# A change to a kernel

A Trainium2 kernel in Tile. Each change is traced through the code before it is run; then its result is given, and at the end why.

## The reference

~~~python
import jax, jax.numpy as jnp
from jax import lax
import numpy as np
D_MODEL = 2048
BATCH = 1
SEQ = 512
DEPTH = 1
CHUNK = 64
Q_BLOCK = 128
D_MIX = D_MODEL
HGRN_WIDTH = D_MIX // 2
HGRN_DK = 128
HGRN_HEADS = HGRN_WIDTH // HGRN_DK
HGRN_DV = HGRN_WIDTH // HGRN_HEADS
FOX_WIDTH = D_MIX - HGRN_WIDTH
FOX_HEAD_DIM = 128
FOX_HEADS = FOX_WIDTH // FOX_HEAD_DIM
D_FF = ((8 * D_MODEL // 3 + 255) // 256) * 256
CONV_WIDTH = 3
EPS = 1e-6
FOX_GATE_BIAS_OFFSET = 2.0
IN_SIZES = (HGRN_HEADS * HGRN_DK, HGRN_HEADS * HGRN_DK, HGRN_WIDTH, HGRN_WIDTH,
            FOX_WIDTH, FOX_WIDTH, FOX_WIDTH, FOX_HEADS)
D_IN = sum(IN_SIZES)
kernel_name = "hymba_hgrn2_fox_convffn_block"
def rmsnorm(x, gain):
    x32 = x.astype(jnp.float32)
    y = x32 * lax.rsqrt(jnp.mean(x32 * x32, axis=-1, keepdims=True) + EPS) * gain.astype(jnp.float32)
    return y.astype(x.dtype)
def gla_chunkwise(q, k, v, logf):
    B, H, L, DK = q.shape
    DV = v.shape[-1]
    N = L // CHUNK
    r = lambda t: t.reshape(B, H, N, CHUNK, t.shape[-1])
    q, k, v, logf = r(q), r(k), r(v), r(logf)
    b = jnp.cumsum(logf, axis=-2)
    b_last = b[..., -1:, :]
    q_dec = q * jnp.exp(b)
    k_dec = k * jnp.exp(-b)
    k_end = k * jnp.exp(b_last - b)
    mask = jnp.tril(jnp.ones((CHUNK, CHUNK), dtype=bool))
    attn = jnp.einsum('bhnck,bhnsk->bhncs', q_dec, k_dec)
    attn = jnp.where(mask, attn, 0.0)
    o_intra = jnp.einsum('bhncs,bhnsv->bhncv', attn, v)
    chunk_decay = jnp.exp(b_last[..., 0, :])
    def step(S, xs):
        qd, ke, vv, dc = xs
        o = jnp.einsum('bhck,bhkv->bhcv', qd, S)
        S = dc[..., None] * S + jnp.einsum('bhck,bhcv->bhkv', ke, vv)
        return S, o
    xs = (jnp.moveaxis(q_dec, 2, 0), jnp.moveaxis(k_end, 2, 0),
          jnp.moveaxis(v, 2, 0), jnp.moveaxis(chunk_decay, 2, 0))
    S0 = jnp.zeros((B, H, DK, DV), jnp.float32)
    _, o_inter = lax.scan(step, S0, xs)
    o = o_intra + jnp.moveaxis(o_inter, 0, 2)
    return o.reshape(B, H, L, DV)
def hgrn2_mixer(q, f_logit, inp, g, lb, norm_gain):
    B, L, _ = q.shape
    dt = q.dtype
    heads = lambda t, d: t.reshape(B, L, HGRN_HEADS, d).transpose(0, 2, 1, 3).astype(jnp.float32)
    qh = heads(q, HGRN_DK) * (HGRN_DK ** -0.5)
    zh = heads(f_logit, HGRN_DK)
    vh = heads(inp, HGRN_DV)
    lbh = lb.astype(jnp.float32).reshape(HGRN_HEADS, HGRN_DK)[None, :, None, :]
    f = lbh + (1.0 - lbh) * jax.nn.sigmoid(zh)
    kh = 1.0 - f
    o = gla_chunkwise(qh, kh, vh, jnp.log(f))
    o = o * lax.rsqrt(jnp.mean(o * o, axis=-1, keepdims=True) + EPS) * norm_gain.astype(jnp.float32)
    o = o * jax.nn.silu(heads(g, HGRN_DV))
    return o.transpose(0, 2, 1, 3).reshape(B, L, HGRN_WIDTH).astype(dt)
def fox_mixer(q, k, v, f_logit, gate_bias):
    B, L, _ = q.shape
    dt = q.dtype
    heads = lambda t: t.reshape(B, L, FOX_HEADS, FOX_HEAD_DIM).transpose(0, 2, 1, 3)
    qh, kh, vh = heads(q), heads(k), heads(v)
    logf = jax.nn.log_sigmoid(f_logit.astype(jnp.float32) + gate_bias.astype(jnp.float32))
    c = jnp.cumsum(logf, axis=1).transpose(0, 2, 1)
    scale = FOX_HEAD_DIM ** -0.5
    kpos = jnp.arange(L)
    def one_block(blk):
        start = blk * Q_BLOCK
        qb = lax.dynamic_slice_in_dim(qh, start, Q_BLOCK, axis=2)
        cb = lax.dynamic_slice_in_dim(c, start, Q_BLOCK, axis=2)
        s = jnp.einsum('bhqd,bhkd->bhqk', qb, kh).astype(jnp.float32) * scale
        s = s + cb[..., :, None] - c[..., None, :]
        qpos = start + jnp.arange(Q_BLOCK)
        s = jnp.where(kpos[None, :] <= qpos[:, None], s, -jnp.inf)
        p = jax.nn.softmax(s, axis=-1)
        return jnp.einsum('bhqk,bhkd->bhqd', p.astype(vh.dtype), vh)
    out = lax.map(one_block, jnp.arange(L // Q_BLOCK))
    out = out.transpose(1, 0, 3, 2, 4).reshape(B, L, FOX_WIDTH)
    return out.astype(dt)
def conv_ffn(h, w_gate, w_up, conv_w, conv_b, w_down):
    L = h.shape[1]
    a = h @ w_gate
    a_pad = jnp.pad(a, ((0, 0), (CONV_WIDTH - 1, 0), (0, 0)))
    a = sum(conv_w[j] * a_pad[:, j:j + L] for j in range(CONV_WIDTH)) + conv_b
    return (jax.nn.silu(a) * (h @ w_up)) @ w_down
def setup_inputs(seed: int = 0) -> dict:
    key = jax.random.key(seed)
    ks = jax.random.split(key, 16)
    nrm = lambda k, shape, s: jax.random.normal(k, shape, jnp.float32) * s
    return {
        'x': nrm(ks[0], (BATCH, SEQ, D_MODEL), 1.0),
        'norm1_gain': 1.0 + nrm(ks[1], (DEPTH, D_MODEL), 0.02),
        'w_in': nrm(ks[2], (DEPTH, D_MODEL, D_IN), D_MODEL ** -0.5),
        'hgrn_lb_param': nrm(ks[3], (DEPTH + 1, HGRN_HEADS * HGRN_DK), 0.5),
        'hgrn_norm_gain': 1.0 + nrm(ks[4], (DEPTH, HGRN_DV), 0.02),
        'fox_gate_bias': FOX_GATE_BIAS_OFFSET + nrm(ks[5], (DEPTH, FOX_HEADS), 0.1),
        'w_out': nrm(ks[6], (DEPTH, D_MIX, D_MODEL), D_MIX ** -0.5),
        'norm2_gain': 1.0 + nrm(ks[7], (DEPTH, D_MODEL), 0.02),
        'w_ffn_gate': nrm(ks[8], (DEPTH, D_MODEL, D_FF), D_MODEL ** -0.5),
        'w_ffn_up': nrm(ks[9], (DEPTH, D_MODEL, D_FF), D_MODEL ** -0.5),
        'ffn_conv_w': nrm(ks[10], (DEPTH, CONV_WIDTH, D_FF), CONV_WIDTH ** -0.5),
        'ffn_conv_b': nrm(ks[11], (DEPTH, D_FF), 0.02),
        'w_ffn_down': nrm(ks[12], (DEPTH, D_FF, D_MODEL), D_FF ** -0.5),
        'final_norm_gain': 1.0 + nrm(ks[13], (D_MODEL,), 0.02),
    }
def reference(x, norm1_gain, w_in, hgrn_lb_param, hgrn_norm_gain, fox_gate_bias, w_out,
              norm2_gain, w_ffn_gate, w_ffn_up, ffn_conv_w, ffn_conv_b, w_ffn_down,
              final_norm_gain):
    split_points = [int(v) for v in np.cumsum(IN_SIZES)[:-1]]
    lb_all = jnp.cumsum(jax.nn.softmax(hgrn_lb_param.astype(jnp.float32), axis=0), axis=0)
    for l in range(DEPTH):
        h = rmsnorm(x, norm1_gain[l])
        proj = h @ w_in[l]
        q_a, f_a, i_a, g_a, q_b, k_b, v_b, f_b = jnp.split(proj, split_points, axis=-1)
        o_a = hgrn2_mixer(q_a, f_a, i_a, g_a, lb_all[l], hgrn_norm_gain[l])
        o_b = fox_mixer(q_b, k_b, v_b, f_b, fox_gate_bias[l])
        x = x + jnp.concatenate([o_a, o_b], axis=-1) @ w_out[l]
        h = rmsnorm(x, norm2_gain[l])
        x = x + conv_ffn(h, w_ffn_gate[l], w_ffn_up[l], ffn_conv_w[l], ffn_conv_b[l], w_ffn_down[l])
    return rmsnorm(x, final_norm_gain)
_drawn_inputs = setup_inputs
def setup_inputs(seed=0):
    import zlib
    import numpy as np
    out = dict(_drawn_inputs(seed))
    spreads = {}
    factors = {'norm1_gain': 2.73,
     'hgrn_norm_gain': 6.597,
     'fox_gate_bias': 3.868,
     'norm2_gain': 4.107,
     'ffn_conv_b': 6.111,
     'final_norm_gain': 2.776}
    for name, (base, spread) in spreads.items():
        noise = np.random.default_rng([zlib.crc32(name.encode()), seed]).standard_normal(out[name].shape)
        drawn = base * np.exp(spread * noise) if base else spread * noise
        out[name] = __import__('jax').numpy.asarray(drawn.astype(out[name].dtype))
    for name, factor in factors.items():
        out[name] = (out[name] * factor).astype(out[name].dtype)
    return out
~~~

## The kernel

This version passes the check below.

~~~python
from contextlib import ExitStack
import concourse.bass as bass
import concourse.tile as tile
from concourse import mybir
from concourse._compat import with_exitstack
from concourse.masks import make_identity
F32 = mybir.dt.float32
F32R = mybir.dt.float32r
I32 = mybir.dt.int32
AF = mybir.ActivationFunctionType
ALU = mybir.AluOpType
AX = mybir.AxisListType
P = 128
T = 512
D = 2048
KT = D // P
NH = 8
FF = 5632
NF = FF // P
GF = 11
NG = NF // GF
EPS = 1e-6
SCALE = 128.0**-0.5
NEG = -1.0e30
RAW = 1024
PIECE = 512
C_G1, C_G2, C_G3 = 0, 16, 32
C_LB = 48
C_HG = 64
C_CW = 65
C_CB = C_CW + 3 * NF
C_FB = C_CB + NF
N_C = C_FB + 1
@with_exitstack
def tile_hymba_block(ctx: ExitStack, tc: tile.TileContext, xT, wst, wfb, consts, out):
    nc = tc.nc
    v, s, pe, gp = nc.vector, nc.scalar, nc.tensor, nc.gpsimd
    cp = ctx.enter_context(tc.tile_pool(name="cp", bufs=1))
    pa = ctx.enter_context(tc.tile_pool(name="pa", bufs=32))
    po = ctx.enter_context(tc.tile_pool(name="po", bufs=34))
    px = ctx.enter_context(tc.tile_pool(name="px", bufs=16))
    wr = ctx.enter_context(tc.tile_pool(name="wr", bufs=3))
    wp = ctx.enter_context(tc.tile_pool(name="wp", bufs=4))
    sm = ctx.enter_context(tc.tile_pool(name="sm", bufs=2))
    mm = ctx.enter_context(tc.tile_pool(name="mm", bufs=4, space=bass.MemoryType.PSUM))
    mx = ctx.enter_context(tc.tile_pool(name="mx", bufs=4, space=bass.MemoryType.PSUM))
    def A():
        return pa.tile([P, T], F32R, name="at", tag="a")
    def O(dt=F32, shape=(P, T)):
        return po.tile(list(shape), dt, name="ot", tag="o")
    def X():
        return px.tile([P, T], F32, name="xt", tag="x")
    def MM():
        return mm.tile([P, T], F32, name="mmt", tag="mm")
    def MX():
        return mx.tile([P, T], F32, name="mxt", tag="mx")
    def f32(ap):
        return ap.bitcast(F32)
    con = cp.tile([P, N_C], F32, name="con")
    gp.dma_start(out=con, in_=consts)
    ident = cp.tile([P, P], F32, name="ident")
    make_identity(nc, ident)
    ones = cp.tile([P, P], F32, name="ones")
    gp.memset(ones, 1.0)
    onesd = cp.tile([P, P], F32, name="onesd")
    gp.memset(onesd, 1.0 / P)
    epst = cp.tile([P, 1], F32, name="epst")
    gp.memset(epst, EPS)
    causal = cp.tile([P, P], F32, name="causal")
    gp.memset(causal, 1.0)
    gp.affine_select(out=causal, in_=causal, compare_op=ALU.is_ge, fill=0.0, base=0,
                     pattern=[[1, P]], channel_multiplier=-1)
    cmask = cp.tile([P, P], F32, name="cmask")
    gp.memset(cmask, 0.0)
    gp.affine_select(out=cmask, in_=cmask, compare_op=ALU.is_ge, fill=NEG, base=0,
                     pattern=[[-1, P]], channel_multiplier=1)
    class Stream:
        def __init__(self):
            self.n = 0
            self.parts = {}
        def block(self):
            n = self.n
            self.n += 1
            piece, off = divmod(n * P, PIECE)
            if piece not in self.parts:
                r, roff = divmod(piece * PIECE, RAW)
                if roff == 0:
                    self.raw = wr.tile([P, RAW], F32, name="raw", tag="raw")
                    nc.sync.dma_start(out=self.raw, in_=wst[r])
                hi = wp.tile([P, PIECE], F32R, name="whi", tag="whi")
                lo = wp.tile([P, PIECE], F32R, name="wlo", tag="wlo")
                src = self.raw[:, roff:roff + PIECE]
                s.activation(hi, src, AF.Copy)
                v.tensor_tensor(lo, src, f32(hi), op=ALU.subtract)
                self.parts = {piece: (hi, lo)}
            hi, lo = self.parts[piece]
            return hi, lo, off
    ws = Stream()
    def unit(ps, ks, hs, first=True, last=True):
        for i, k in enumerate(ks):
            hi, lo, off = ws.block()
            a = hi[:, off:off + P]
            b = lo[:, off:off + P]
            xh, xl = hs[k]
            pe.matmul(ps, lhsT=a, rhs=xh, start=(first and i == 0), stop=False)
            pe.matmul(ps, lhsT=a, rhs=xl, start=False, stop=False)
            pe.matmul(ps, lhsT=b, rhs=xh, start=False, stop=(last and i == len(ks) - 1))
    def split_scaled(src, g):
        hi, lo = A(), A()
        s.activation(hi, src, AF.Copy, scale=g)
        v.scalar_tensor_tensor(lo, src, g, f32(hi), op0=ALU.mult, op1=ALU.subtract)
        return hi, lo
    def square_acc(acc, src, first):
        if first:
            s.activation(acc, src, AF.Square)
        else:
            sq = sm.tile([P, T], F32, name="sq", tag="sq")
            s.activation(sq, src, AF.Square)
            v.tensor_tensor(acc, acc, sq, op=ALU.add)
    def rms_stats(acc):
        st = MX()
        for i in range(4):
            pe.matmul(st[:, i:i + 1], lhsT=acc[:, i * P:(i + 1) * P], rhs=ones[:, 0:1], start=True, stop=True)
        va = sm.tile([P, 4], F32, name="va")
        v.tensor_scalar(va, st[:, 0:4], 1.0 / D, EPS, op0=ALU.mult, op1=ALU.add)
        sd = sm.tile([P, 4], F32, name="sd")
        s.activation(sd, va, AF.Sqrt)
        r0 = sm.tile([P, 4], F32, name="r0")
        v.reciprocal(r0, sd)
        t0 = sm.tile([P, 4], F32, name="t0")
        v.tensor_tensor(t0, r0, r0, op=ALU.mult)
        v.tensor_tensor(t0, t0, va, op=ALU.mult)
        v.tensor_scalar(t0, t0, -0.5, 1.5, op0=ALU.mult, op1=ALU.add)
        rt = sm.tile([P, 4], F32, name="rt", tag="rt")
        v.tensor_tensor(rt, r0, t0, op=ALU.mult)
        dg = sm.tile([P, T], F32, name="dg", tag="sq")
        for i in range(4):
            v.tensor_scalar_mul(dg[:, i * P:(i + 1) * P], ident, rt[:, i:i + 1])
        bc = MX()
        pe.matmul(bc, lhsT=ones, rhs=dg, start=True, stop=True)
        return rt, bc
    xs, hs = [], []
    for k in range(KT):
        xk = X()
        nc.sync.dma_start(out=xk, in_=xT[k * P:(k + 1) * P, :])
        xs.append(xk)
        hs.append(split_scaled(xk, con[:, C_G1 + k:C_G1 + k + 1]))
    def v_unit():
        pss = [MM() for _ in range(4)]
        for k in range(KT):
            blocks = [ws.block() for _ in range(4)]
            hi, lo, _ = blocks[0]
            xh, xl = hs[k]
            for i in range(4):
                ts = slice(i * P, (i + 1) * P)
                pe.matmul(pss[i], lhsT=xh[:, ts], rhs=hi, start=(k == 0), stop=False)
                pe.matmul(pss[i], lhsT=xl[:, ts], rhs=hi, start=False, stop=False)
                pe.matmul(pss[i], lhsT=xh[:, ts], rhs=lo, start=False, stop=(k == KT - 1))
        return pss
    def v_out(pss):
        vt = []
        for i in range(4):
            t = X()
            s.activation(t, pss[i], AF.Copy, scale=rt1[:, i:i + 1])
            vt.append(t)
        return vt
    pss0 = v_unit()
    acc1 = O()
    for k in range(KT):
        square_acc(acc1, xs[k], k == 0)
    rt1, bc1 = rms_stats(acc1)
    rt1k = cp.tile([P, 4], F32, name="rt1k")
    v.tensor_copy(rt1k, rt1)
    rt1 = rt1k
    R = cp.tile([P, T], F32, name="R", tag="R")
    s.activation(R, bc1, AF.Copy)
    vts = v_out(pss0)
    lbp = con[:, C_LB:C_LB + 16].rearrange("p (r h) -> p r h", r=2)
    lmx = cp.tile([P, NH], F32, name="lmx")
    v.tensor_tensor(lmx, lbp[:, 0, :], lbp[:, 1, :], op=ALU.max)
    le = cp.tile([P, 2, NH], F32, name="le")
    for r in range(2):
        v.tensor_tensor(le[:, r, :], lbp[:, r, :], lmx, op=ALU.subtract)
    s.activation(le, le, AF.Exp)
    v.tensor_tensor(lmx, le[:, 0, :], le[:, 1, :], op=ALU.add)
    v.reciprocal(lmx, lmx)
    lb = cp.tile([P, NH], F32, name="lb")
    v.tensor_tensor(lb, le[:, 0, :], lmx, op=ALU.mult)
    lc = cp.tile([P, NH], F32, name="lc")
    v.tensor_tensor(lc, le[:, 1, :], lmx, op=ALU.mult)
    nlc = cp.tile([P, NH], F32, name="nlc")
    v.tensor_scalar_mul(nlc, lc, -1.0)
    fst = O()
    gp.memset(fst, 0.0)
    scl = {}
    for nm in ("qm", "qi", "km", "ke"):
        scl[nm] = [cp.tile([P, 4, 2], F32, name=f"s{nm}{b}") for b in range(2)]
        for b in range(2):
            gp.memset(scl[nm][b], 1.0)
    oo = []
    def hgrn(h, vt):
        hd = h % 4
        vs = slice(hd * P, (hd + 1) * P)
        pz = MM()
        unit(pz, range(KT), hs)
        z = O()
        v.tensor_tensor(z, pz, R, op=ALU.mult)
        s.activation(z, z, AF.Sigmoid)
        f = O()
        v.tensor_scalar(f, z, lc[:, h:h + 1], lb[:, h:h + 1], op0=ALU.mult, op1=ALU.add)
        v.tensor_scalar(z, z, nlc[:, h:h + 1], lc[:, h:h + 1], op0=ALU.mult, op1=ALU.add)
        fv = f.rearrange("p (c t) -> p c t", t=64)
        fs = fst.rearrange("p (c t) -> p c t", t=64)
        v.tensor_copy(fs[:, :, 0:1], fv[:, :, 0:1])
        v.memset(fv[:, :, 0:1], 0.0)
        e = O()
        v.tensor_tensor_scan(e, f, fst, 0.0, op0=ALU.mult, op1=ALU.add)
        ei = O()
        for b in range(2):
            v.reciprocal(ei[:, b * 256:(b + 1) * 256], e[:, b * 256:(b + 1) * 256])
        ev = e.rearrange("p (c b t) -> p c b t", b=2, t=64)
        eiv = ei.rearrange("p (c b t) -> p c b t", b=2, t=64)
        sq, si, sk, se = (scl[n][h % 2] for n in ("qm", "qi", "km", "ke"))
        v.tensor_copy(sq[:, :, 0:1], eiv[:, :, 0, 63:64])
        v.tensor_copy(si[:, :, 1:2], ev[:, :, 0, 63:64])
        v.tensor_copy(sk[:, :, 0:1], ev[:, :, 0, 63:64])
        v.tensor_tensor(se[:, :, 0:1], ev[:, :, 0, 63:64], ev[:, :, 1, 63:64], op=ALU.mult)
        v.tensor_copy(se[:, :, 1:2], ev[:, :, 1, 63:64])
        v.tensor_tensor(z, z, ei, op=ALU.mult)
        def scaled(src, sc):
            t = O()
            v.tensor_tensor(t.rearrange("p (c b t) -> p c b t", b=2, t=64),
                            src.rearrange("p (c b t) -> p c b t", b=2, t=64),
                            sc.unsqueeze(3).broadcast_to([P, 4, 2, 64]), op=ALU.mult)
            return t
        ke = scaled(z, se)
        km = scaled(z, sk)
        pt = MX()
        for c in range(4):
            pe.transpose(pt[:, c * P:(c + 1) * P], ke[:, c * P:(c + 1) * P], ident)
        ket = O()
        s.activation(ket, pt, AF.Copy)
        pq = MM()
        unit(pq, range(KT), hs)
        q = O()
        v.scalar_tensor_tensor(q, pq, SCALE, R, op0=ALU.mult, op1=ALU.mult)
        v.tensor_tensor(q, q, e, op=ALU.mult)
        qm = scaled(q, sq)
        qi = scaled(q, si)
        pat = MX()
        for c in range(4):
            c0 = c * P
            pe.matmul(pat[0:64, c0:c0 + P], lhsT=km[:, c0:c0 + 64], rhs=qm[:, c0:c0 + P], start=True, stop=True)
            pe.matmul(pat[64:128, c0 + 64:c0 + P], lhsT=km[:, c0 + 64:c0 + P], rhs=qm[:, c0 + 64:c0 + P],
                      start=True, stop=True)
        at = O()
        gp.memset(at, 0.0)
        av = at.rearrange("p (c t) -> p c t", t=P)
        pv = pat.rearrange("p (c t) -> p c t", t=P)
        ci = causal.bitcast(I32)
        v.copy_predicated(av[0:64], ci[0:64].unsqueeze(1).broadcast_to([64, 4, P]), pv[0:64])
        v.copy_predicated(av[64:128, :, 64:128],
                          ci[64:128, 64:128].unsqueeze(1).broadcast_to([64, 4, 64]), pv[64:128, :, 64:128])
        psu = MX()
        for c in range(3):
            pe.matmul(psu[:, c * P:(c + 1) * P], lhsT=ket[:, c * P:(c + 1) * P], rhs=vt[c][:, vs],
                      start=True, stop=True)
        S = O()
        s.activation(S[:, 0:P], psu[:, 0:P], AF.Copy)
        for c in range(1, 3):
            v.scalar_tensor_tensor(S[:, c * P:(c + 1) * P], S[:, (c - 1) * P:c * P], se[:, c, 0:1],
                                   psu[:, c * P:(c + 1) * P], op0=ALU.mult, op1=ALU.add)
        pout = MX()
        for c in range(4):
            cs = slice(c * P, (c + 1) * P)
            pe.matmul(pout[:, cs], lhsT=vt[c][:, vs], rhs=at[:, cs], start=True, stop=(c == 0))
            if c:
                pe.matmul(pout[:, cs], lhsT=S[:, (c - 1) * P:c * P], rhs=qi[:, cs], start=False, stop=True)
        osq = O()
        s.activation(osq, pout, AF.Square)
        pms = MX()
        pe.matmul(pms, lhsT=onesd, rhs=osq, start=True, stop=True)
        rs = O()
        s.activation(rs, pms, AF.Sqrt, bias=epst)
        for b in range(2):
            v.reciprocal(rs[:, b * 256:(b + 1) * 256], rs[:, b * 256:(b + 1) * 256])
        o = O()
        v.scalar_tensor_tensor(o, pout, con[:, C_HG:C_HG + 1], rs, op0=ALU.mult, op1=ALU.mult)
        pg = MM()
        unit(pg, range(KT), hs)
        g = O()
        v.tensor_tensor(g, pg, R, op=ALU.mult)
        sg = O()
        s.activation(sg, g, AF.Sigmoid)
        v.tensor_tensor(g, g, sg, op=ALU.mult)
        v.tensor_tensor(o, o, g, op=ALU.mult)
        oo.append(o)
    for h in range(4):
        hgrn(h, vts)
    vts = v_out(v_unit())
    for h in range(4, 8):
        hgrn(h, vts)
    wf = cp.tile([P, KT, NH], F32, name="wf")
    gp.dma_start(out=wf, in_=wfb)
    wfh = cp.tile([P, KT, NH], F32R, name="wfh")
    s.activation(wfh, wf, AF.Copy)
    wfl = cp.tile([P, KT, NH], F32R, name="wfl")
    v.tensor_tensor(wfl, wf, f32(wfh), op=ALU.subtract)
    pf = MM()
    for k in range(KT):
        pe.matmul(pf[0:NH], lhsT=wfh[:, k], rhs=hs[k][0], start=(k == 0), stop=False)
        pe.matmul(pf[0:NH], lhsT=wfh[:, k], rhs=hs[k][1], start=False, stop=False)
        pe.matmul(pf[0:NH], lhsT=wfl[:, k], rhs=hs[k][0], start=False, stop=(k == KT - 1))
    def O8():
        return O(F32, (NH, T))
    lx = O8()
    v.tensor_tensor(lx, pf[0:NH], R[0:NH], op=ALU.mult)
    v.tensor_scalar(lx, lx, con[0:NH, C_FB:C_FB + 1], None, op0=ALU.add)
    ex = O8()
    v.scalar_tensor_tensor(ex, lx, -1.0, lx, op0=ALU.mult, op1=ALU.max)
    s.activation(ex, ex, AF.Exp, scale=-1.0)
    v.tensor_scalar(lx, lx, 0.0, None, op0=ALU.min)
    dn = O8()
    v.tensor_scalar(dn, ex, 2.0, None, op0=ALU.add)
    v.reciprocal(dn, dn)
    v.tensor_tensor(ex, ex, dn, op=ALU.mult)
    s2 = O8()
    v.tensor_tensor(s2, ex, ex, op=ALU.mult)
    v.tensor_scalar_mul(dn, s2, 1.0 / 17)
    for n in (15, 13, 11, 9, 7, 5, 3):
        v.scalar_tensor_tensor(dn, dn, 1.0 / n, s2, op0=ALU.add, op1=ALU.mult)
    v.scalar_tensor_tensor(dn, dn, 1.0, ex, op0=ALU.add, op1=ALU.mult)
    v.scalar_tensor_tensor(lx, dn, -2.0, lx, op0=ALU.mult, op1=ALU.add)
    v.memset(dn, 1.0)
    cc = O8()
    v.tensor_tensor_scan(cc, dn, lx, 0.0, op0=ALU.mult, op1=ALU.add)
    pcq = MX()
    for i in range(4):
        pe.transpose(pcq[:, i * NH:(i + 1) * NH], cc[:, i * P:(i + 1) * P], ident[0:NH, 0:NH])
    cq = cp.tile([P, 4, NH], F32, name="cq")
    s.activation(cq, pcq[:, 0:4 * NH].rearrange("p (i h) -> p i h", h=NH), AF.Copy)
    def fox(h, vt):
        hd = h % 4
        vs = slice(hd * P, (hd + 1) * P)
        pk = MM()
        unit(pk, range(KT), hs)
        kk = O()
        v.tensor_tensor(kk, pk, R, op=ALU.mult)
        pq = MM()
        unit(pq, range(KT), hs)
        q = O()
        v.scalar_tensor_tensor(q, pq, SCALE, R, op0=ALU.mult, op1=ALU.mult)
        pcb = MX()
        pe.matmul(pcb, lhsT=ident[0:NH, h:h + 1].broadcast_to([NH, P]), rhs=cc, start=True, stop=True)
        cb = O()
        s.activation(cb, pcb, AF.Copy)
        pts = [O() for _ in range(4)]
        for i in range(4):
            n = (i + 1) * P
            sp = MX()
            pe.matmul(sp[:, 0:n], lhsT=q[:, i * P:n], rhs=kk[:, 0:n], start=True, stop=True)
            t = O()
            v.scalar_tensor_tensor(t[:, 0:n], sp[:, 0:n], cq[:, i, h:h + 1], cb[:, 0:n],
                                   op0=ALU.add, op1=ALU.subtract)
            v.tensor_tensor(t[:, i * P:n], t[:, i * P:n], cmask, op=ALU.add)
            nm = sm.tile([P, 1], F32, name="nm")
            v.reduce_max(nm, t[:, 0:n], axis=AX.X, negate=True)
            rs = sm.tile([P, 1], F32, name="rs")
            s.activation(t[:, 0:n], t[:, 0:n], AF.Exp, bias=nm, accum_out=rs)
            v.reciprocal(rs, rs)
            v.tensor_scalar_mul(t[:, 0:n], t[:, 0:n], rs)
            pp = MX()
            for j in range(i + 1):
                pe.transpose(pp[:, j * P:(j + 1) * P], t[:, j * P:(j + 1) * P], ident)
            for j in range(i + 1):
                s.activation(pts[j][:, (i - j) * P:(i - j + 1) * P], pp[:, j * P:(j + 1) * P], AF.Copy)
        pout = MX()
        for j in range(4):
            pe.matmul(pout[:, j * P:T], lhsT=vt[j][:, vs], rhs=pts[j][:, 0:T - j * P],
                      start=(j == 0), stop=(j == 3))
        o = O()
        s.activation(o, pout, AF.Copy)
        oo.append(o)
    for half in range(2):
        vts = v_out(v_unit())
        for h in range(4 * half, 4 * half + 4):
            fox(h, vts)
    x1 = []
    for d in range(KT):
        t = X()
        gp.dma_start(out=t, in_=xT[d * P:(d + 1) * P, :])
        x1.append(t)
    os_ = []
    for k in range(KT):
        hi, lo = O(F32R), O(F32R)
        s.activation(hi, oo[k], AF.Copy)
        v.tensor_tensor(lo, oo[k], f32(hi), op=ALU.subtract)
        os_.append((hi, lo))
    h2 = []
    acc2 = O()
    for d in range(KT):
        ps = MM()
        unit(ps, range(KT), os_)
        v.tensor_tensor(x1[d], x1[d], ps, op=ALU.add)
        h2.append(split_scaled(x1[d], con[:, C_G2 + d:C_G2 + d + 1]))
        square_acc(acc2, x1[d], d == 0)
    _, bc2 = rms_stats(acc2)
    R2 = cp.tile([P, T], F32, name="R2", tag="R")
    s.activation(R2, bc2, AF.Copy)
    def glu(f):
        cw = con[:, C_CW + 3 * f:C_CW + 3 * f + 3]
        pg = MM()
        unit(pg, range(KT), h2)
        a = O()
        v.tensor_tensor(a, pg, R2, op=ALU.mult)
        t = O()
        s.activation(t, a, AF.Identity, scale=cw[:, 2:3], bias=con[:, C_CB + f:C_CB + f + 1])
        v.scalar_tensor_tensor(t[:, 1:T], a[:, 0:T - 1], cw[:, 1:2], t[:, 1:T], op0=ALU.mult, op1=ALU.add)
        v.scalar_tensor_tensor(t[:, 2:T], a[:, 0:T - 2], cw[:, 0:1], t[:, 2:T], op0=ALU.mult, op1=ALU.add)
        s.activation(t, t, AF.Silu)
        pu = MM()
        unit(pu, range(KT), h2)
        u = O()
        v.tensor_tensor(u, pu, R2, op=ALU.mult)
        v.tensor_tensor(u, u, t, op=ALU.mult)
        hi, lo = O(F32R), O(F32R)
        s.activation(hi, u, AF.Copy)
        v.tensor_tensor(lo, u, f32(hi), op=ALU.subtract)
        return hi, lo
    acc3 = O()
    def down(g, acts):
        for d in range(KT):
            ps = MX()
            unit(ps, range(GF), acts)
            v.tensor_tensor(x1[d], x1[d], ps, op=ALU.add)
            if g == NG - 1:
                square_acc(acc3, x1[d], d == 0)
    acts = [glu(f) for f in range(GF)]
    for g in range(NG):
        nxt = []
        if g + 1 < NG:
            nxt.append(glu((g + 1) * GF))
        down(g, acts)
        if g + 1 < NG:
            nxt += [glu((g + 1) * GF + j) for j in range(1, GF)]
        acts = nxt
    _, bc3 = rms_stats(acc3)
    for d in range(KT):
        y = O()
        v.scalar_tensor_tensor(y, x1[d], con[:, C_G3 + d:C_G3 + d + 1], bc3, op0=ALU.mult, op1=ALU.mult)
        nc.sync.dma_start(out=out[d * P:(d + 1) * P, :], in_=y)
def _weights(w_in, w_out, w_gate, w_up, w_down):
    import numpy as np
    def cols(w, c0, n):
        return w[:, c0:c0 + n].reshape(-1, P, n).transpose(1, 0, 2).reshape(P, -1)
    W = 1024
    parts = []
    for half in range(2):
        parts.append(cols(w_in, 2 * W + half * 512, 512))
        for h in range(4 * half, 4 * half + 4):
            parts += [cols(w_in, c * W + h * P, P) for c in (1, 0, 3)]
    for half in range(2):
        parts.append(cols(w_in, 6 * W + half * 512, 512))
        for h in range(4 * half, 4 * half + 4):
            parts += [cols(w_in, c * W + h * P, P) for c in (5, 4)]
    parts += [cols(w_out, d * P, P) for d in range(KT)]
    def glu(f):
        return [cols(w_gate, f * P, P), cols(w_up, f * P, P)]
    for f in range(GF):
        parts += glu(f)
    for g in range(NG):
        if g + 1 < NG:
            parts += glu((g + 1) * GF)
        rows = w_down[g * GF * P:(g + 1) * GF * P]
        parts += [cols(rows, d * P, P) for d in range(KT)]
        if g + 1 < NG:
            for j in range(1, GF):
                parts += glu((g + 1) * GF + j)
    n = sum(p.shape[1] for p in parts) // RAW
    out = np.empty((n, P, RAW), np.float32)
    flat = np.concatenate(parts, axis=1)
    out[:] = flat.reshape(P, n, RAW).transpose(1, 0, 2)
    return out
def kernel(**inputs):
    import numpy as np
    import concourse.bacc as bacc
    from concourse.bass_utils import run_bass_kernel_spmd
    a = {k: np.asarray(x) for k, x in inputs.items()}
    w_in = a["w_in"][0]
    arrays = {
        "xT": np.ascontiguousarray(a["x"][0].T),
        "wst": _weights(w_in, a["w_out"][0], a["w_ffn_gate"][0], a["w_ffn_up"][0], a["w_ffn_down"][0]),
        "wfb": np.ascontiguousarray(w_in[:, 7168:7176].reshape(KT, P, NH).transpose(1, 0, 2)),
    }
    con = np.zeros((P, N_C), np.float32)
    con[:, C_G1:C_G1 + 16] = a["norm1_gain"][0].reshape(KT, P).T
    con[:, C_G2:C_G2 + 16] = a["norm2_gain"][0].reshape(KT, P).T
    con[:, C_G3:C_G3 + 16] = a["final_norm_gain"].reshape(KT, P).T
    con[:, C_LB:C_LB + 16] = a["hgrn_lb_param"].reshape(2, NH, P).transpose(2, 0, 1).reshape(P, 16)
    con[:, C_HG] = a["hgrn_norm_gain"][0]
    con[:, C_CW:C_CW + 3 * NF] = a["ffn_conv_w"][0].reshape(3, NF, P).transpose(2, 1, 0).reshape(P, 3 * NF)
    con[:, C_CB:C_CB + NF] = a["ffn_conv_b"][0].reshape(NF, P).T
    con[0:NH, C_FB] = a["fox_gate_bias"][0]
    arrays["consts"] = con
    nc = bacc.Bacc("TRN2", target_bir_lowering=False, num_devices=1)
    aps = [nc.dram_tensor(n, arrays[n].shape, F32, kind="ExternalInput").ap() for n in ("xT", "wst", "wfb", "consts")]
    y = nc.dram_tensor("yT", (D, T), F32, kind="ExternalOutput").ap()
    with tile.TileContext(nc) as tc:
        tile_hymba_block(tc, *aps, y)
    r = run_bass_kernel_spmd(nc, [arrays], core_ids=[0])
    return np.ascontiguousarray(r.results[0]["yT"].T)[None]
~~~

## The check

Each version is built for the chip and then run in the instruction-level simulator with its race detector on. The run must end, and the outputs must be finite and agree with the reference within bounds. A version can fail by a data race, a semaphore race, a deadlock, NaN or inf, wrong values, a read of memory that it has not written, or a refusal by the build. The simulator fills memory that was never written with NaN and refuses most reads of bytes that still belong to an earlier tile. Tile gives a tile its slot at its first write; tiles of one tag take their slots in the order in which the code first writes them, while other ready work may be reordered; a deadlock over slots is found when the kernel is built.

## Change 1, to the kernel above

~~~diff
--- before.py
+++ after.py
@@ -24,6 +24,10 @@
 NEG = -1.0e30
 RAW = 1024
 PIECE = 512
+HT = T // 2
+NLATE = 4
+WOPEN = 4
+FBW = 40
 C_G1, C_G2, C_G3 = 0, 16, 32
 C_LB = 48
 C_HG = 64
@@ -44,8 +48,8 @@
     sm = ctx.enter_context(tc.tile_pool(name="sm", bufs=2))
     mm = ctx.enter_context(tc.tile_pool(name="mm", bufs=4, space=bass.MemoryType.PSUM))
     mx = ctx.enter_context(tc.tile_pool(name="mx", bufs=4, space=bass.MemoryType.PSUM))
-    def A():
-        return pa.tile([P, T], F32R, name="at", tag="a")
+    def A(dt=F32):
+        return pa.tile([P, T], dt, name="at", tag="a")
     def O(dt=F32, shape=(P, T)):
         return po.tile(list(shape), dt, name="ot", tag="o")
     def X():
@@ -57,13 +61,13 @@
     def f32(ap):
         return ap.bitcast(F32)
     con = cp.tile([P, N_C], F32, name="con")
-    gp.dma_start(out=con, in_=consts)
+    s.dma_start(out=con, in_=consts)
     ident = cp.tile([P, P], F32, name="ident")
     make_identity(nc, ident)
     ones = cp.tile([P, P], F32, name="ones")
     gp.memset(ones, 1.0)
-    onesd = cp.tile([P, P], F32, name="onesd")
-    gp.memset(onesd, 1.0 / P)
+    onesd = cp.tile([P, P], F32R, name="onesd")
+    gp.memset(f32(onesd), 1.0 / P)
     epst = cp.tile([P, 1], F32, name="epst")
     gp.memset(epst, EPS)
     causal = cp.tile([P, P], F32, name="causal")
@@ -78,7 +82,7 @@
         def __init__(self):
             self.n = 0
             self.parts = {}
-        def block(self):
+        def block(self, new=None):
             n = self.n
             self.n += 1
             piece, off = divmod(n * P, PIECE)
@@ -86,70 +90,89 @@
                 r, roff = divmod(piece * PIECE, RAW)
                 if roff == 0:
                     self.raw = wr.tile([P, RAW], F32, name="raw", tag="raw")
-                    nc.sync.dma_start(out=self.raw, in_=wst[r])
-                hi = wp.tile([P, PIECE], F32R, name="whi", tag="whi")
-                lo = wp.tile([P, PIECE], F32R, name="wlo", tag="wlo")
+                    step = PIECE if r == 0 else RAW
+                    for c in range(0, RAW, step):
+                        nc.sync.dma_start(out=self.raw[:, c:c + step], in_=wst[r, :, c:c + step])
+                if new is None:
+                    hi = wp.tile([P, PIECE], F32R, name="whi", tag="whi")
+                    lo = wp.tile([P, PIECE], F32R, name="wlo", tag="wlo")
+                else:
+                    hi, lo = new(F32R), new(F32R)
                 src = self.raw[:, roff:roff + PIECE]
                 s.activation(hi, src, AF.Copy)
                 v.tensor_tensor(lo, src, f32(hi), op=ALU.subtract)
                 self.parts = {piece: (hi, lo)}
             hi, lo = self.parts[piece]
-            return hi, lo, off
+            return hi[:, off:off + P], lo[:, off:off + P]
+        def four(self):
+            got = [self.block() for _ in range(4)]
+            (hi, lo), = self.parts.values()
+            return hi, lo
     ws = Stream()
+    def mms(ps, blocks, hs, first=True, last=True, ts=slice(0, T)):
+        n = len(blocks)
+        for i, (k, a, b) in enumerate(blocks):
+            xh, xl = hs[k]
+            pe.matmul(ps, lhsT=a, rhs=xh[:, ts], start=(first and i == 0), stop=False)
+            pe.matmul(ps, lhsT=a, rhs=xl[:, ts], start=False, stop=False)
+            pe.matmul(ps, lhsT=b, rhs=xh[:, ts], start=False, stop=(last and i == n - 1))
     def unit(ps, ks, hs, first=True, last=True):
         for i, k in enumerate(ks):
-            hi, lo, off = ws.block()
-            a = hi[:, off:off + P]
-            b = lo[:, off:off + P]
-            xh, xl = hs[k]
-            pe.matmul(ps, lhsT=a, rhs=xh, start=(first and i == 0), stop=False)
-            pe.matmul(ps, lhsT=a, rhs=xl, start=False, stop=False)
-            pe.matmul(ps, lhsT=b, rhs=xh, start=False, stop=(last and i == len(ks) - 1))
-    def split_scaled(src, g):
-        hi, lo = A(), A()
-        s.activation(hi, src, AF.Copy, scale=g)
-        v.scalar_tensor_tensor(lo, src, g, f32(hi), op0=ALU.mult, op1=ALU.subtract)
+            mms(ps, [(k, *ws.block())], hs, first and i == 0, last and i == len(ks) - 1)
+    def split(src, new, scale=None):
+        hi, lo = new(F32R), new(F32R)
+        if scale is None:
+            s.activation(hi, src, AF.Copy)
+            v.tensor_tensor(lo, src, f32(hi), op=ALU.subtract)
+        else:
+            s.activation(hi, src, AF.Copy, scale=scale)
+            v.scalar_tensor_tensor(lo, src, scale, f32(hi), op0=ALU.mult, op1=ALU.subtract)
         return hi, lo
     def square_acc(acc, src, first):
         if first:
             s.activation(acc, src, AF.Square)
         else:
             sq = sm.tile([P, T], F32, name="sq", tag="sq")
+            sq = sq[:, 0:src.shape[1]]
             s.activation(sq, src, AF.Square)
             v.tensor_tensor(acc, acc, sq, op=ALU.add)
     def rms_stats(acc):
+        n = acc.shape[1]
+        m = n // P
         st = MX()
-        for i in range(4):
+        for i in range(m):
             pe.matmul(st[:, i:i + 1], lhsT=acc[:, i * P:(i + 1) * P], rhs=ones[:, 0:1], start=True, stop=True)
-        va = sm.tile([P, 4], F32, name="va")
-        v.tensor_scalar(va, st[:, 0:4], 1.0 / D, EPS, op0=ALU.mult, op1=ALU.add)
-        sd = sm.tile([P, 4], F32, name="sd")
+        va = sm.tile([P, 4], F32, name="va")[:, 0:m]
+        v.tensor_scalar(va, st[:, 0:m], 1.0 / D, EPS, op0=ALU.mult, op1=ALU.add)
+        sd = sm.tile([P, 4], F32, name="sd")[:, 0:m]
         s.activation(sd, va, AF.Sqrt)
-        r0 = sm.tile([P, 4], F32, name="r0")
+        r0 = sm.tile([P, 4], F32, name="r0")[:, 0:m]
         v.reciprocal(r0, sd)
-        t0 = sm.tile([P, 4], F32, name="t0")
+        t0 = sm.tile([P, 4], F32, name="t0")[:, 0:m]
         v.tensor_tensor(t0, r0, r0, op=ALU.mult)
         v.tensor_tensor(t0, t0, va, op=ALU.mult)
         v.tensor_scalar(t0, t0, -0.5, 1.5, op0=ALU.mult, op1=ALU.add)
-        rt = sm.tile([P, 4], F32, name="rt", tag="rt")
+        rt = sm.tile([P, 4], F32, name="rt", tag="rt")[:, 0:m]
         v.tensor_tensor(rt, r0, t0, op=ALU.mult)
-        dg = sm.tile([P, T], F32, name="dg", tag="sq")
-        for i in range(4):
+        dg = sm.tile([P, T], F32, name="dg", tag="sq")[:, 0:n]
+        for i in range(m):
             v.tensor_scalar_mul(dg[:, i * P:(i + 1) * P], ident, rt[:, i:i + 1])
         bc = MX()
-        pe.matmul(bc, lhsT=ones, rhs=dg, start=True, stop=True)
-        return rt, bc
-    xs, hs = [], []
-    for k in range(KT):
+        pe.matmul(bc[:, 0:n], lhsT=ones, rhs=dg, start=True, stop=True)
+        return rt, bc[:, 0:n]
+    hs = []
+    acc1 = O()
+    def load_x(k):
         xk = X()
         nc.sync.dma_start(out=xk, in_=xT[k * P:(k + 1) * P, :])
-        xs.append(xk)
-        hs.append(split_scaled(xk, con[:, C_G1 + k:C_G1 + k + 1]))
-    def v_unit():
+        hs.append(split(xk, A, con[:, C_G1 + k:C_G1 + k + 1]))
+        square_acc(acc1, xk, k == 0)
+    def v_unit(before=None):
         pss = [MM() for _ in range(4)]
         for k in range(KT):
-            blocks = [ws.block() for _ in range(4)]
-            hi, lo, _ = blocks[0]
+            if before:
+                before(k)
+            hi, lo = ws.four()
             xh, xl = hs[k]
             for i in range(4):
                 ts = slice(i * P, (i + 1) * P)
@@ -161,20 +184,34 @@
         vt = []
         for i in range(4):
             t = X()
-            s.activation(t, pss[i], AF.Copy, scale=rt1[:, i:i + 1])
+            if i % 2 == 0:
+                s.activation(t, pss[i], AF.Copy, scale=rt1[:, i:i + 1])
+            else:
+                v.tensor_scalar_mul(t, pss[i], rt1[:, i:i + 1])
             vt.append(t)
         return vt
-    pss0 = v_unit()
-    acc1 = O()
-    for k in range(KT):
-        square_acc(acc1, xs[k], k == 0)
-    rt1, bc1 = rms_stats(acc1)
-    rt1k = cp.tile([P, 4], F32, name="rt1k")
-    v.tensor_copy(rt1k, rt1)
-    rt1 = rt1k
+    def v_out_split(pss):
+        vt = []
+        for i in range(3):
+            hi = px.tile([P, T], F32R, name="xt", tag="x")
+            s.activation(hi, pss[i], AF.Copy, scale=rt1[:, i:i + 1])
+            lo = px.tile([P, T], F32R, name="xt", tag="x")
+            v.scalar_tensor_tensor(lo, pss[i], rt1[:, i:i + 1], f32(hi), op0=ALU.mult, op1=ALU.subtract)
+            vt.append((hi, lo))
+        t = X()
+        v.tensor_scalar_mul(t, pss[3], rt1[:, 3:4])
+        vt.append(t)
+        return vt
+    rt1 = cp.tile([P, 4], F32, name="rt1")
     R = cp.tile([P, T], F32, name="R", tag="R")
-    s.activation(R, bc1, AF.Copy)
-    vts = v_out(pss0)
+    def before(k):
+        for j in range(2 * k, min(2 * k + 2, KT)):
+            load_x(j)
+        if k == 13:
+            rt, bc = rms_stats(acc1)
+            v.tensor_copy(rt1, rt)
+            s.activation(R, bc, AF.Copy)
+    vts = v_out(v_unit(before))
     lbp = con[:, C_LB:C_LB + 16].rearrange("p (r h) -> p r h", r=2)
     lmx = cp.tile([P, NH], F32, name="lmx")
     v.tensor_tensor(lmx, lbp[:, 0, :], lbp[:, 1, :], op=ALU.max)
@@ -250,17 +287,12 @@
         pat = MX()
         for c in range(4):
             c0 = c * P
-            pe.matmul(pat[0:64, c0:c0 + P], lhsT=km[:, c0:c0 + 64], rhs=qm[:, c0:c0 + P], start=True, stop=True)
-            pe.matmul(pat[64:128, c0 + 64:c0 + P], lhsT=km[:, c0 + 64:c0 + P], rhs=qm[:, c0 + 64:c0 + P],
-                      start=True, stop=True)
+            pe.matmul(pat[:, c0:c0 + P], lhsT=km[:, c0:c0 + P], rhs=qm[:, c0:c0 + P], start=True, stop=True)
         at = O()
         gp.memset(at, 0.0)
-        av = at.rearrange("p (c t) -> p c t", t=P)
-        pv = pat.rearrange("p (c t) -> p c t", t=P)
-        ci = causal.bitcast(I32)
-        v.copy_predicated(av[0:64], ci[0:64].unsqueeze(1).broadcast_to([64, 4, P]), pv[0:64])
-        v.copy_predicated(av[64:128, :, 64:128],
-                          ci[64:128, 64:128].unsqueeze(1).broadcast_to([64, 4, 64]), pv[64:128, :, 64:128])
+        v.copy_predicated(at.rearrange("p (c t) -> p c t", t=P),
+                          causal.bitcast(I32).unsqueeze(1).broadcast_to([P, 4, P]),
+                          pat.rearrange("p (c t) -> p c t", t=P))
         psu = MX()
         for c in range(3):
             pe.matmul(psu[:, c * P:(c + 1) * P], lhsT=ket[:, c * P:(c + 1) * P], rhs=vt[c][:, vs],
@@ -279,7 +311,8 @@
         osq = O()
         s.activation(osq, pout, AF.Square)
         pms = MX()
-        pe.matmul(pms, lhsT=onesd, rhs=osq, start=True, stop=True)
+        for i, part in enumerate(split(osq, O)):
+            pe.matmul(pms, lhsT=onesd, rhs=part, start=(i == 0), stop=(i == 1))
         rs = O()
         s.activation(rs, pms, AF.Sqrt, bias=epst)
         for b in range(2):
@@ -300,21 +333,26 @@
     vts = v_out(v_unit())
     for h in range(4, 8):
         hgrn(h, vts)
-    wf = cp.tile([P, KT, NH], F32, name="wf")
-    gp.dma_start(out=wf, in_=wfb)
-    wfh = cp.tile([P, KT, NH], F32R, name="wfh")
-    s.activation(wfh, wf, AF.Copy)
-    wfl = cp.tile([P, KT, NH], F32R, name="wfl")
-    v.tensor_tensor(wfl, wf, f32(wfh), op=ALU.subtract)
+    wfs = []
+    for i in range(2):
+        raw = sm.tile([P, 8, NH], F32, name="wf")
+        gp.dma_start(out=raw, in_=wfb[:, 8 * i:8 * i + 8])
+        wf = O(F32R, (P, 8, FBW))
+        gp.memset(f32(wf), 0.0)
+        s.activation(wf[:, :, 0:NH], raw, AF.Copy)
+        v.tensor_tensor(wf[:, :, 32:FBW], raw, f32(wf[:, :, 0:NH]), op=ALU.subtract)
+        wfs.append(wf)
     pf = MM()
     for k in range(KT):
-        pe.matmul(pf[0:NH], lhsT=wfh[:, k], rhs=hs[k][0], start=(k == 0), stop=False)
-        pe.matmul(pf[0:NH], lhsT=wfh[:, k], rhs=hs[k][1], start=False, stop=False)
-        pe.matmul(pf[0:NH], lhsT=wfl[:, k], rhs=hs[k][0], start=False, stop=(k == KT - 1))
+        for i in range(2):
+            pe.matmul(pf[0:FBW], lhsT=wfs[k // 8][:, k % 8], rhs=hs[k][i],
+                      start=(k == 0 and i == 0), stop=(k == KT - 1 and i == 1))
     def O8():
         return O(F32, (NH, T))
     lx = O8()
-    v.tensor_tensor(lx, pf[0:NH], R[0:NH], op=ALU.mult)
+    s.activation(lx, pf[32:FBW], AF.Copy)
+    v.tensor_tensor(lx, lx, pf[0:NH], op=ALU.add)
+    v.tensor_tensor(lx, lx, R[0:NH], op=ALU.mult)
     v.tensor_scalar(lx, lx, con[0:NH, C_FB:C_FB + 1], None, op0=ALU.add)
     ex = O8()
     v.scalar_tensor_tensor(ex, lx, -1.0, lx, op0=ALU.mult, op1=ALU.max)
@@ -338,6 +376,14 @@
     for i in range(4):
         pe.transpose(pcq[:, i * NH:(i + 1) * NH], cc[:, i * P:(i + 1) * P], ident[0:NH, 0:NH])
     cq = cp.tile([P, 4, NH], F32, name="cq")
+    c2 = O(F32R, (FBW, T))
+    gp.memset(f32(c2), 0.0)
+    s.activation(c2[0:NH], cc, AF.Copy)
+    v.tensor_tensor(c2[32:FBW], cc, f32(c2[0:NH]), op=ALU.subtract)
+    sel = cp.tile([FBW, NH], F32R, name="sel")
+    gp.memset(f32(sel), 0.0)
+    s.activation(sel[0:NH], ident[0:NH, 0:NH], AF.Copy)
+    s.activation(sel[32:FBW], ident[32:FBW, 32:FBW], AF.Copy)
     s.activation(cq, pcq[:, 0:4 * NH].rearrange("p (i h) -> p i h", h=NH), AF.Copy)
     def fox(h, vt):
         hd = h % 4
@@ -351,14 +397,20 @@
         q = O()
         v.scalar_tensor_tensor(q, pq, SCALE, R, op0=ALU.mult, op1=ALU.mult)
         pcb = MX()
-        pe.matmul(pcb, lhsT=ident[0:NH, h:h + 1].broadcast_to([NH, P]), rhs=cc, start=True, stop=True)
+        pe.matmul(pcb, lhsT=sel[:, h:h + 1].broadcast_to([FBW, P]), rhs=c2, start=True, stop=True)
         cb = O()
         s.activation(cb, pcb, AF.Copy)
-        pts = [O() for _ in range(4)]
+        kh, kl = split(kk, O)
+        qh, ql = split(q, O)
+        pts = [(O(F32R), O(F32R)) for _ in range(3)]
+        last = sm.tile([P, P], F32, name="last")
         for i in range(4):
             n = (i + 1) * P
             sp = MX()
-            pe.matmul(sp[:, 0:n], lhsT=q[:, i * P:n], rhs=kk[:, 0:n], start=True, stop=True)
+            if i == 0:
+                pe.matmul(sp[:, 0:n], lhsT=q[:, 0:n], rhs=kk[:, 0:n], start=True, stop=True)
+            else:
+                mms(sp[:, 0:n], [(0, qh[:, i * P:n], ql[:, i * P:n])], [(kh, kl)], ts=slice(0, n))
             t = O()
             v.scalar_tensor_tensor(t[:, 0:n], sp[:, 0:n], cq[:, i, h:h + 1], cb[:, 0:n],
                                    op0=ALU.add, op1=ALU.subtract)
@@ -373,16 +425,24 @@
             for j in range(i + 1):
                 pe.transpose(pp[:, j * P:(j + 1) * P], t[:, j * P:(j + 1) * P], ident)
             for j in range(i + 1):
-                s.activation(pts[j][:, (i - j) * P:(i - j + 1) * P], pp[:, j * P:(j + 1) * P], AF.Copy)
+                src = pp[:, j * P:(j + 1) * P]
+                if j == 3:
+                    s.activation(last, src, AF.Copy)
+                else:
+                    cs = slice(i * P, n)
+                    s.activation(pts[j][0][:, cs], src, AF.Copy)
+                    v.tensor_tensor(pts[j][1][:, cs], src, f32(pts[j][0][:, cs]), op=ALU.subtract)
         pout = MX()
-        for j in range(4):
-            pe.matmul(pout[:, j * P:T], lhsT=vt[j][:, vs], rhs=pts[j][:, 0:T - j * P],
-                      start=(j == 0), stop=(j == 3))
+        for j in range(3):
+            hi, lo = vt[j]
+            mms(pout[:, j * P:T], [(0, hi[:, vs], lo[:, vs])], [pts[j]], first=(j == 0), last=False,
+                ts=slice(j * P, T))
+        pe.matmul(pout[:, 3 * P:T], lhsT=vt[3][:, vs], rhs=last, start=False, stop=True)
         o = O()
         s.activation(o, pout, AF.Copy)
         oo.append(o)
     for half in range(2):
-        vts = v_out(v_unit())
+        vts = v_out_split(v_unit())
         for h in range(4 * half, 4 * half + 4):
             fox(h, vts)
     x1 = []
@@ -390,20 +450,23 @@
         t = X()
         gp.dma_start(out=t, in_=xT[d * P:(d + 1) * P, :])
         x1.append(t)
-    os_ = []
-    for k in range(KT):
-        hi, lo = O(F32R), O(F32R)
-        s.activation(hi, oo[k], AF.Copy)
-        v.tensor_tensor(lo, oo[k], f32(hi), op=ALU.subtract)
-        os_.append((hi, lo))
+    os_ = [split(o, A) for o in oo]
     h2 = []
     acc2 = O()
-    for d in range(KT):
+    def x1_out(d, ps):
+        v.tensor_tensor(x1[d], x1[d], ps, op=ALU.add)
+        h2.append(split(x1[d], O, con[:, C_G2 + d:C_G2 + d + 1]))
+        square_acc(acc2, x1[d], d == 0)
+    pss = [MM() for _ in range(WOPEN)]
+    for ps in pss:
+        unit(ps, range(KT - 1), os_, last=False)
+    for d, ps in enumerate(pss):
+        unit(ps, [KT - 1], os_, first=False)
+        x1_out(d, ps)
+    for d in range(WOPEN, KT):
         ps = MM()
         unit(ps, range(KT), os_)
-        v.tensor_tensor(x1[d], x1[d], ps, op=ALU.add)
-        h2.append(split_scaled(x1[d], con[:, C_G2 + d:C_G2 + d + 1]))
-        square_acc(acc2, x1[d], d == 0)
+        x1_out(d, ps)
     _, bc2 = rms_stats(acc2)
     R2 = cp.tile([P, T], F32, name="R2", tag="R")
     s.activation(R2, bc2, AF.Copy)
@@ -411,44 +474,49 @@
         cw = con[:, C_CW + 3 * f:C_CW + 3 * f + 3]
         pg = MM()
         unit(pg, range(KT), h2)
-        a = O()
+        a = A()
         v.tensor_tensor(a, pg, R2, op=ALU.mult)
-        t = O()
+        t = A()
         s.activation(t, a, AF.Identity, scale=cw[:, 2:3], bias=con[:, C_CB + f:C_CB + f + 1])
         v.scalar_tensor_tensor(t[:, 1:T], a[:, 0:T - 1], cw[:, 1:2], t[:, 1:T], op0=ALU.mult, op1=ALU.add)
         v.scalar_tensor_tensor(t[:, 2:T], a[:, 0:T - 2], cw[:, 0:1], t[:, 2:T], op0=ALU.mult, op1=ALU.add)
         s.activation(t, t, AF.Silu)
         pu = MM()
         unit(pu, range(KT), h2)
-        u = O()
+        u = A()
         v.tensor_tensor(u, pu, R2, op=ALU.mult)
         v.tensor_tensor(u, u, t, op=ALU.mult)
-        hi, lo = O(F32R), O(F32R)
-        s.activation(hi, u, AF.Copy)
-        v.tensor_tensor(lo, u, f32(hi), op=ALU.subtract)
-        return hi, lo
-    acc3 = O()
-    def down(g, acts):
+        return split(u, A)
+    acts = [glu(f) for f in range(GF)]
+    for g in range(NG - 1):
+        nxt = [glu((g + 1) * GF)]
         for d in range(KT):
             ps = MX()
             unit(ps, range(GF), acts)
             v.tensor_tensor(x1[d], x1[d], ps, op=ALU.add)
-            if g == NG - 1:
-                square_acc(acc3, x1[d], d == 0)
-    acts = [glu(f) for f in range(GF)]
-    for g in range(NG):
-        nxt = []
-        if g + 1 < NG:
-            nxt.append(glu((g + 1) * GF))
-        down(g, acts)
-        if g + 1 < NG:
-            nxt += [glu((g + 1) * GF + j) for j in range(1, GF)]
+        nxt += [glu((g + 1) * GF + j) for j in range(1, GF)]
         acts = nxt
-    _, bc3 = rms_stats(acc3)
-    for d in range(KT):
-        y = O()
-        v.scalar_tensor_tensor(y, x1[d], con[:, C_G3 + d:C_G3 + d + 1], bc3, op0=ALU.mult, op1=ALU.mult)
-        nc.sync.dma_start(out=out[d * P:(d + 1) * P, :], in_=y)
+    acc3 = O()
+    for d in range(KT - NLATE):
+        ps = MX()
+        unit(ps, range(GF), acts)
+        v.tensor_tensor(x1[d], x1[d], ps, op=ALU.add)
+        square_acc(acc3, x1[d], d == 0)
+    late = [[(k, *ws.block(O)) for k in range(GF)] for _ in range(NLATE)]
+    for half in range(2):
+        ts = slice(half * HT, (half + 1) * HT)
+        for d in range(KT - NLATE, KT):
+            ps = MX()[:, 0:HT]
+            mms(ps, late[d - KT + NLATE], acts, ts=ts)
+            v.tensor_tensor(x1[d][:, ts], x1[d][:, ts], ps, op=ALU.add)
+            square_acc(acc3[:, ts], x1[d][:, ts], False)
+        _, bc3 = rms_stats(acc3[:, ts])
+        for d in range(0, KT, 2):
+            y = O(F32, (P, 2, HT))
+            for i in range(2):
+                v.scalar_tensor_tensor(y[:, i], x1[d + i][:, ts], con[:, C_G3 + d + i:C_G3 + d + i + 1], bc3,
+                                       op0=ALU.mult, op1=ALU.mult)
+            nc.sync.dma_start(out=out[d * P:(d + 2) * P, ts].rearrange("(i p) t -> p i t", p=P), in_=y)
 def _weights(w_in, w_out, w_gate, w_up, w_down):
     import numpy as np
     def cols(w, c0, n):
@@ -463,7 +531,10 @@
         parts.append(cols(w_in, 6 * W + half * 512, 512))
         for h in range(4 * half, 4 * half + 4):
             parts += [cols(w_in, c * W + h * P, P) for c in (5, 4)]
-    parts += [cols(w_out, d * P, P) for d in range(KT)]
+    last = D - P
+    parts += [cols(w_out[:last], d * P, P) for d in range(WOPEN)]
+    parts += [cols(w_out[last:], d * P, P) for d in range(WOPEN)]
+    parts += [cols(w_out, d * P, P) for d in range(WOPEN, KT)]
     def glu(f):
         return [cols(w_gate, f * P, P), cols(w_up, f * P, P)]
     for f in range(GF):
~~~

### Trace

1. Hunks, in order.
- Constants `HT`, `NLATE`, `WOPEN`, `FBW`.
- `A(dt)`, `con` loaded on the scalar queue, `onesd` as F32R.
- `Stream.block(new)`, `four`, `mms`, `unit`, `split`.
- Width-generic `square_acc` and `rms_stats`.
- x loads and the first statistics moved inside `v_unit(before)`; `v_out` split over two engines; `v_out_split` (7 tiles of tag x).
- hgrn: `pat` becomes one 128x128 product per chunk with one `copy_predicated`; the mean of squares uses split operands.
- Gate weights as two tag-o tiles 40 wide, then `c2` and `sel`.
- fox: split products, `pts` pairs, `last`.
- w_out: four groups left open in `mm`, `os_` in tag a, `h2` in tag o; glu temporaries in tag a.
- Tail: late weights in tag o, half-width finish. Host: w_out order.

2. SBUF bytes per partition.
- Rings: pa 65536, po 69632, px 32768, wr 12288, wp 16384, sq 4096, which is 200704.
- cp, padded to 32: con 992, five 512-byte masks 2560, epst 32, R 2048, lmx/le/lb/lc/nlc 192, rt1 32, scl 256, cq 128, sel 32, which is 6272.
- Small sm tiles: 7 x 2 x 32 = 448, wf 512, last 1024, which is 1984.
- Total 208960 against about 208 KiB. It fits by about 3,900 bytes. PSUM remains 4 + 4 banks.

3. Does the stream stay aligned? `four` calls `block` four times and unpacks the single entry of `parts`. Each v_unit step starts at a multiple of 4 blocks. For r = 0 two DMAs fill columns 0:512 and 512:1024, covering both reads. Before the late weights the last group has used 12 x 11 = 132 blocks, or 33 pieces, so the 44 late blocks are exactly 11 pieces and 22 tag-o tiles. No late block lies in a wp tile that could be recycled.

4. w_out order. The device takes 4 x 15 blocks, then 4 x 1, then 12 x 16. The host writes `w_out[:last]` with last = 1920 (15 blocks) for d = 0..3, then the final 128 rows for d = 0..3, then whole columns. The orders agree. The second visit has first=False, so start is False, and each group owns its bank; no bits are cleared in between.

5. Slots.
- Tag a: `hs` takes 32; `os_` takes 32 as `hs` is freed by the last fox query unit. glu: 22 acts plus 2 for the next plus a, t, u and a pair is at most 29 before acts are freed.
- Tag o in the last fox head: 15 `oo`, `c2`, cc, kk, q, cb, kh/kl/qh/ql, six `pts` make 30, leaving room for t and o.
- `h2` 32 plus acc2 is 33 of 34, once `oo` has been read by `split`. acc3 follows acc2. Late 22 plus acc3 leaves 11 for `y`.
- Tag x: 7 + 7 = 14 of 16 at the second fox half. The x1 loads wait for V tiles whose readers come earlier in the code.
No cycle appears.

6. First statistics. `before(k)` loads x 2k and 2k+1, so at k = 7 all 16 are in and `rms_stats` at k = 13 has every square. At k = 0 `hs[0]` exists before it is indexed. `rt1` and `R` are written before `v_out` reads them.

7. Gate path. Columns 0:8 of `wf` hold hi, 32:40 hold lo, the rest 0. Outputs are `pf[0:40]`; `pf[32:FBW]` starts on a quadrant. Only one PSUM tensor enters each vector instruction. `c2` rows 0:8 and 32:40 match `sel`, and the zero rows between were set by memset. The result is hi + lo of cc. `memset` through a bitcast onto F32R bytes is legal as far as the printed lines show; the Trainium skill does not say more.

8. fox. `pts[j]` now uses absolute columns: i writes i*P:n, and the read is j*P:T for j = 0..2, all written by i = j..3. `last` is the j = 3, i = 3 block. In `pout` the j = 0 start covers 512 columns; later products accumulate. The first start clears the bank only once.

9. hgrn `pat`. Formerly rows 64:128 were computed only for columns c0+64:c0+P. Now `lhsT=km[:, c0:c0 + P], rhs=qm[:, c0:c0 + P]` also computes keys of the second half against queries of the first. What magnitude has that quadrant?
- `sq[:, :, 0]` = 1/e63, so first-half `qm` at t = 0 is about q * f0 / e63, near exp(L1), L1 being the first half's summed -log f.
- `sk[:, :, 1]` stays 1.0, so second-half `km` at its last row is z / e127, near exp(L2), because e restarts at 64.
- The product is near exp(L1 + L2). The other three quadrants are bounded by exp(L1), exp(L2) or 1.

10. Does L1 + L2 reach fp32's limit, about 88.7? The logit has standard deviation about 2.73 (norm1_gain factor 2.73, w_in scale 1/sqrt(2048)). lb is a sigmoid of a difference with deviation 0.707; over 1024 channels its minimum is near 0.09. For lb = 0.09 the mean of -log f under that logit is about 0.86. Over 128 steps that is about 110, with spread about 9; each half alone is about 55. So the single halves stay finite, as the passing code and the reference need, while the new quadrant reaches about e^108, which is inf. Channels with lb up to about 0.13 come near it as well, about six expected.

11. Does the mask close it? `causal` is 0 for s in 64..127, t in 0..63, so `copy_predicated` leaves the zeros of `at` there, and no inf enters `pout`. The output values would stay right. However, the non-finite values are written to `pat` by the PE and the predicated copy now takes all of `pat` as its operand, where previously the quadrant was neither made nor read. A simulator that inspects values on the way meets them in one of the first heads.

12. Mean of squares. `split(osq, O)` gives hi and lo, multiplied by 1/128, an exact power of two; accumulation start/stop is right. hgrn's tag-o peak is about 19 + 8, under 34.

13. Tail. `acc3[:, ts]` gets 12 full-width squares then 4 half-width ones. `ps` is 256 columns of a bank. `y` of (P, 2, HT) matches `(i p) t -> p i t`. bc3 is one PSUM input per instruction.

14. Weighing. Order, slots, space and indices close. The remaining fault is the overflow in the new `pat` quadrant, close to certain numerically for these inputs. The doubt is whether a masked, unconsumed inf is counted. If only outputs are inspected, the version passes. The forecast is non-finite values on the way.

Verdict before the run: it produces NaN or inf (chance of passing: 40 in 100).

### Result

The version produced NaN or inf.

~~~text
NonfiniteError: mxt_766 has 878 nonfinite elements, 1.3397216796875%
~~~

## Trying a fix

Steps 9 to 11 found this fault. In the message, 878 is 1.3397216796875% of 65536, exactly one 128 by 512 tile, `mxt_766`, likely a head's `pat`. Its second-half-key, first-half-query quadrants overflow before the mask. This repair neither forms them nor reads them.

~~~diff
--- before.py
+++ after.py
@@ -288,10 +288,15 @@
         for c in range(4):
             c0 = c * P
-            pe.matmul(pat[:, c0:c0 + P], lhsT=km[:, c0:c0 + P], rhs=qm[:, c0:c0 + P], start=True, stop=True)
+            pe.matmul(pat[0:64, c0:c0 + P], lhsT=km[:, c0:c0 + 64], rhs=qm[:, c0:c0 + P], start=True, stop=True)
+            pe.matmul(pat[64:128, c0 + 64:c0 + P], lhsT=km[:, c0 + 64:c0 + P], rhs=qm[:, c0 + 64:c0 + P],
+                      start=True, stop=True)
         at = O()
         gp.memset(at, 0.0)
-        v.copy_predicated(at.rearrange("p (c t) -> p c t", t=P),
-                          causal.bitcast(I32).unsqueeze(1).broadcast_to([P, 4, P]),
-                          pat.rearrange("p (c t) -> p c t", t=P))
+        av = at.rearrange("p (c t) -> p c t", t=P)
+        pv = pat.rearrange("p (c t) -> p c t", t=P)
+        ci = causal.bitcast(I32)
+        v.copy_predicated(av[0:64], ci[0:64].unsqueeze(1).broadcast_to([64, 4, P]), pv[0:64])
+        v.copy_predicated(av[64:128, :, 64:128],
+                          ci[64:128, 64:128].unsqueeze(1).broadcast_to([64, 4, 64]), pv[64:128, :, 64:128])
         psu = MX()
         for c in range(3):
~~~

The two products leave rows 64:128 against the first 64 queries unformed, and the two predicated copies read only written parts of `pat`; `at` keeps its zeros there. These forms passed in the kernel before the change. No tile or byte is added. What remains is a fault hidden behind the first one in the gate path, the split products of `fox` or the half-width tail. Their indices, zero rows and slots close on paper, so a pass is likely. Chance of passing: 88 in 100.

The patched version passed the check.

The pass confirms that `pat` was the overflowing tile and that the rest of change 1 holds in the simulator; the patched version was not run on a chip. The patch cures the overflow: the values are no longer formed. It gives up change 1's single product per chunk and its single predicated copy. Other factors in `sq` and `sk` would not help, since the three needed quadrants tie them together.

## Why change 1 failed

A mask applied after a matmul does not limit what the matmul writes, and this check objects to nonfinite elements of a tile that a later instruction takes in its operand, even where the mask discards them. That rule rests on the message and the passing repair.

On a chip `causal` is 0 there, so `at` keeps its zeros and by the code the outputs should stay right.

The trace in hindsight. Right outcome and right cause. Step 9 found the new quadrant and its scale factors; step 10 compared the summed exponent with fp32's limit. Three side statements are false, and none bears on the verdict. Step 5 counts `cc` among the live tag-o tiles of the last fox head, but `fox` now reads `c2` instead, so the count is 29 and not 30. Step 6 says that `v_out` reads `R`, but it reads only `rt1`; `R` is first read in `hgrn`. Step 10 expects about six channels with lb up to 0.13, but its own deviation of 0.707 gives about four of 1024.

The space sum recounts to 208960 bytes, about 3,900 below about 212,800. The gate statistics in step 10 were estimates and remain unconfirmed in number.

The failing run and the pass of the patched version together settle the doubt of steps 11 and 14: here masked nonfinite values in `pat`, all of which the predicated copy takes as its operand, are counted. They do not show which head met it first, nor whether the elements are inf or NaN.

To carry over. When several partial matmuls are merged into one full block that a mask trims later, compute the largest exponent in each newly formed quadrant from its operands' scale factors, because this check also rejects nonfinite values that the mask would discard.
